# A change to a kernel

A Trainium2 kernel in raw Bass. Each change is traced through the code before it is run; then its result is given, and at the end why.

## The inputs

From the reference program:

~~~python
D_MODEL = 1024
BATCH = 1
SEQ = 512
DEPTH = 1
N_HEADS = 16
N_KV_HEADS = 2
GROUP = N_HEADS // N_KV_HEADS
HEAD_DIM = 64
WINDOW = 128
BLOCK = 128
ATTN_SCALE = 1.0 / math.sqrt(HEAD_DIM)
NEG_INF = -1e30
POOL_WINDOWS = (2, 4, 8, 16)
N_POOL_GROUPS = len(POOL_WINDOWS)
POOL_GROUP = 128
POOL_W = N_POOL_GROUPS * POOL_GROUP
Q_W = N_HEADS * HEAD_DIM
KV_W = N_KV_HEADS * HEAD_DIM
IN_W = Q_W + 2 * KV_W + POOL_W + 2 * D_MODEL
SPLITS = (Q_W, Q_W + KV_W, Q_W + 2 * KV_W, Q_W + 2 * KV_W + POOL_W, Q_W + 2 * KV_W + POOL_W + D_MODEL)
PEER_HEADS = 8
N_KEYS = 128
N_EXPERTS = N_KEYS * N_KEYS
D_KEY = 256
D_HALF = D_KEY // 2
PEER_TOPK = 16
PEER_CHUNK = 128
EPS = 1e-5
MIX_WIDTH = D_MODEL
RWKV_WIDTH = MIX_WIDTH // 2
RWKV_HEAD_DIM = 64
RWKV_HEADS = RWKV_WIDTH // RWKV_HEAD_DIM
RWKV_DECAY_LORA = 64
RWKV_AAA_LORA = 64
RWKV_GATE_LORA = 128
RWKV_GN_EPS = 64e-5
GLA_WIDTH = MIX_WIDTH - RWKV_WIDTH
GLA_HEADS = 4
GLA_DV = GLA_WIDTH // GLA_HEADS
GLA_DK = GLA_DV // 2
def setup_inputs(seed=0):
    out = dict(first_inputs(seed))
    for name, value in second_inputs(seed + 1).items():
        if name != "x":
            out[name + "_2"] = value
    return out
def setup_inputs(seed=0):
    import zlib
    import numpy as np
    out = dict(_drawn_inputs(seed))
    spreads = {}
    factors = {'attn_sinks': 7.405, 'rwkv_ln_b_2': 6.218, 'gla_a_up_2': 3.82, 'ple_gate_b_2': 8.0}
    for name, (base, spread) in spreads.items():
        noise = np.random.default_rng([zlib.crc32(name.encode()), seed]).standard_normal(out[name].shape)
        drawn = base * np.exp(spread * noise) if base else spread * noise
        out[name] = __import__('jax').numpy.asarray(drawn.astype(out[name].dtype))
    for name, factor in factors.items():
        out[name] = (out[name] * factor).astype(out[name].dtype)
    return out
~~~

## The kernel

This version passes the check below. Parts that the changes do not touch are left out, as marked.

~~~python
from contextlib import ExitStack
import numpy as np
import concourse.bass as bass
from concourse import mybir
F32 = mybir.dt.float32
F32R = mybir.dt.float32r
U32 = mybir.dt.uint32
ALU = mybir.AluOpType
ACT = mybir.ActivationFunctionType
AXX = mybir.AxisListType.X
P = 128
T = 512
D = 1024
DC = D // P
# ... lines 15 to 18 left out
NH, NKV, HD = 16, 2, 64
QC = NH * HD // P
NB = T // P
SCALE = HD ** -0.5
NEG = -1e30
PW = (2, 4, 8, 16)
PH = 8
# ... lines 26 to 34 stand in the diff
RC = 4
GP = 2
FFC = 2816 // P
class Count:
    def __init__(self, sem, base=0, per=0, i=0):
        self.sem, self.start, self.n, self.per, self.i = sem, base, 0, per, i
    def inc(self, ins):
        ins.then_inc(self.sem, 1)
        self.n += 1
# ... lines 44 to 47 left out
class Dense:
    def __init__(self, ctx, nc, ps, weights):
        def sem(name):
            return ctx.enter_context(nc.semaphore(name))
# ... lines 52 to 57 left out
        self.high, self.split, self.used = sem("weights_high_done"), sem("weights_split"), sem("weights_used")
        self.free = [sem(f"accumulator_read{k}") for k in range(BANK)]
        self.slots = 0
# ... lines 61 to 82 left out
class Cursor:
    def __init__(self, dense):
        self.d, self.slots, self.units = dense, dense.slots, dense.units
    def advance(self, slots, units=0):
        self.slots += slots
        self.units += units
# ... lines 89 to 94 left out
    def high(self, act, i, j, per):
        m, d = self.slots + j + SPLIT, self.d
        if isinstance(i, int) and i * per + m >= d.total:
            return
        act.wait_ge(d.loaded[m % RAW], i * (per * 16 // RAW) + (m // RAW + 1) * 16)
        act.wait_ge(d.used, i * per + (self.slots + j + 1))
        act.activation(d.hi[:, m % SPLIT, :], d.raw[:, m % RAW, :], ACT.Copy).then_inc(d.high, 1)
# ... lines 102 to 108 left out
    def run(self, eng, step, turns, per):
        if turns > 1 and self.slots + turns * per + LEAD <= self.d.total:
            with eng.Fori(0, turns) as i:
                for j in range(per):
                    step(eng, i, j, per)
        else:
            for i in range(turns):
                for j in range(per):
                    step(eng, i, j, per)
        self.advance(turns * per)
# ... lines 119 to 121 left out
        at = (self.slots + j) % SPLIT
# ... lines 123 to 125 left out
    def multiply(self, pe, turns, rhs, kts, rhs_wait=None):
        per = len(kts) * BANK
        with pe.Fori(0, turns) as i:
            for k in range(BANK):
                self.free_wait(pe, i, k)
                done = 0
                for j, kt in enumerate(kts):
                    n = k * len(kts) + j
                    self.slot_wait(pe, i, n, per)
                    for t in range(kt):
                        if rhs_wait is not None and k == 0:
                            rhs_wait(done)
                        mm = product(pe, self.d.acc[k], self.weights(n), t, rhs(done), done == 0, done == sum(kts) - 1)
                        done += 1
                    mm.then_inc(self.d.used, 1)
        self.advance(turns * per, turns * BANK)
# ... lines 142 to 154 left out
    def one(self, pe, s, rhs, rhs_wait=None):
        u, at = self.units + s, (self.slots + s) % SPLIT
# ... lines 157 to 182 left out
        def sem(n):
            return ctx.enter_context(nc.semaphore(n))
        self.sq, self.sum, self.rstd_ok, self.full, self.high, self.low = (sem(n) for n in (
            "norm_squares", "norm_summed", "norm_rstd", "norm_scaled", "norm_high", "norm_low"))
        self.squared, self.added, self.reduced = ([sem(f"{n}{w}") for w in range(2)] for n in (
            "norm_chunk_squared", "norm_chunk_added", "norm_total_reduced"))
# ... lines 189 to 191 left out
        self.ps, self.mean, self.eps = ps, mean, eps
        self.n, self.r, self.splits, self.uses = 0, 0, 0, [0, 0]
    def square(self, act, k, src):
        at = self.n + k
# ... lines 196 to 201 left out
        at = self.n + k
# ... lines 203 to 229 left out
    def root(self, act, eps, bank, nth=0):
# ... lines 231 to 239 left out
        at = DC * self.splits
# ... lines 241 to 268 left out
def pair(ctx, nc, name, chunks):
    return tuple(ctx.enter_context(nc.sbuf_tensor(f"{name}_{part}", [P, chunks, T], F32R)) for part in ("high", "low"))
# ... lines 271 to 307 left out
    where, at = {}, 0
# ... lines 309 to 311 left out
    return where, np.ascontiguousarray(np.concatenate([v for _, v in parts], 1))
# ... lines 313 to 318 left out
    n, _, k = t.shape
    return t.reshape(n * k // D, D // k, P, k).transpose(0, 2, 1, 3).reshape(n * k // D, P, D)
def layout_constants():
# ... lines 322 to 328 left out
    ident = np.eye(P, dtype=np.float32)
    iota = np.broadcast_to(np.arange(P, dtype=np.float32)[None, :], (P, P))
    ones = np.ones((P, P), np.float32)
    half = np.kron(np.eye(2), np.ones((64, 64))).astype(np.float32)
    s, t = (np.arange(P) % C)[:, None], np.arange(C)[None, :]
    upper = (s < t).astype(np.float32)
    upper_eq = (s <= t).astype(np.float32)
    levels = []
    m = 1
    while m < C:
# ... lines 339 to 348 stand in the diff
        at += v.shape[1]
    return where, np.ascontiguousarray(np.concatenate([v for _, v in parts], 1).astype(np.float32))
class Kernel:
    def __init__(self, nc):
        self.nc, self.spent = nc, []
    def semaphore(self, name):
# ... lines 355 to 360 left out
def first_mixer(nc, k, dram):
    dense, norm, par, h, ps, consts = k.dense, k.norm, k.par, k.h, k.ps, k.consts
    with ExitStack() as ctx:
        def sb(name, shape, dt=F32):
            return ctx.enter_context(nc.sbuf_tensor(name, shape, dt))
        sem = k.semaphore
# ... lines 367 to 370 left out
        keys = sb("keys_by_channel", [P, P + T])
        vals = sb("values_by_token", [P, NB + 1, P])
# ... lines 373 to 376 left out
        xn = pair(ctx_xn, nc, "mix_in_1", DC)
        vt = ctx_xn.enter_context(nc.sbuf_tensor("values_by_channel", [P, T], F32))
        zeroed, turned = sem("pool_engine_zeroed"), sem("values_turned")
        x_in = [sem(f"x_loaded{n}") for n in range(4)]
        with nc.Block() as block:
            @block.sync
            def _(sp):
                for n in range(4):
                    sp.dma_start(h[:, 2 * n:2 * n + 2, :], dram["x"][:, 2 * n:2 * n + 2, :]).then_inc(x_in[n], 16)
                    if n == 0:
                        sp.dma_start(par.tile, dram["params"]).then_inc(k.boot, 16)
                        sp.dma_start(consts.tile, dram["consts"][:, consts.first:]).then_inc(k.boot, 16)
                w = dense.cursor()
                dense.load_first(sp)
                sp.dma_start(cm[:, :, :], dram["consts"][:, 0:2 * 2 * P].rearrange("p (b n) -> p b n", b=2)).then_inc(k.boot, 16)
                sp.dma_start(gw[:, :, :], dram["w_group"]).then_inc(k.boot, 16)
                w.run(sp, w.load, 3, BANK)
                w.run(sp, w.load, 1, 2)
# ... lines 395 to 402 stand in the diff
                w.run(pool, w.low, 1, 2)
            @block.scalar
            def _(act):
# ... lines 406 to 415 left out
                def gemm_out(dst, bias, func):
                    with act.Fori(0, 2) as i:
                        for n in range(BANK):
                            w.high(act, i, n, BANK)
                            w.full_wait(act, i, n)
                            act.activation(dst(i * BANK + n), dense.acc[n], func,
# ... lines 422 to 428 stand in the diff
                    act.activation(zp[:, n, 16:], dense.acc[n], ACT.Identity,
                                   bias=par("b_pool")[:, n:n + 1]).then_inc(dense.free[n], 1)
                w.advance(BANK, BANK)
                for n, (dst, bias) in enumerate(((keys[:, P:], "b_k"), (vt[:, :], "b_v"))):
                    w.high(act, 0, n, 2)
                    w.full_wait(act, 0, n)
                    act.activation(dst, dense.acc[n], ACT.Identity, bias=par(bias)).then_inc(dense.free[n], 1)
# ... lines 436 to 468 left out
        group_done, group_out, group_split, rounded, split, merged, added, gated = (sem(n) for n in (
            "pool_group_product", "pool_group_scaled", "pool_group_split", "merge_high", "merge_low", "gates_merged",
            "residual_added", "gate_activated"))
        G = len(PW)
# ... lines 473 to 560 left out
def attention(nc, k, q, keys, vals, masks, zp, yp, xn, ga, gp):
    dense, ps, par, consts = k.dense, k.ps, k.par, k.consts
    STEPS, GATES, AHEAD = NB * QC, 2 * DC, 2
    PART = DC * GATES // STEPS
    GATE, SCORE, TURNED, OUT = 0, 2, 6, 7
    with ExitStack() as ctx:
        def sb(name, shape, dt=F32):
            return ctx.enter_context(nc.sbuf_tensor(name, shape, dt))
        sem = k.semaphore
        s = sb("scores", [P, 2, 2, 2 * P])
        e = sb("probabilities", [P, 2, 2, 2 * P])
        pt = sb("probabilities_transposed", [P, 4 * P])
        mx, nm, su, es, den, rc = (sb(n, [P, 2 * STEPS]) for n in (
# ... lines 574 to 577 left out
        inv_in, scored, scaled, chain, negmax, exps, probs, turned, copied, mixed, out, pooled = (
# ... lines 579 to 582 left out
        def score_bank(n):
            return SCORE + 2 * (n % 2)
        def gate_bank(j):
            return ps[:, GATE + j % 2, :]
        def rows(half):
# ... lines 588 to 593 stand in the diff
                sp.dma_start(inv[:, :, :], k.dram["inv_count"]).then_inc(inv_in, 16)
                sp.wait_ge(k.boot, 64)
# ... lines 596 to 599 left out
            def _(pool):
# ... lines 601 to 603 left out
                src, first = zp, 0
                for n, dst in enumerate((w1, w2, w1, w2)):
# ... lines 606 to 609 left out
                    src, first = dst, n % 2
# ... lines 611 to 622 left out
            def _(pe):
                w = dense.cursor()
                def scores(n):
                    c = n % QC
# ... lines 627 to 634 stand in the diff
                    if first == 0:
                        if j >= 2:
# ... lines 637 to 646 left out
                for n in range(STEPS):
                    b = n // QC
                    pe.wait_ge(probs, n + 1)
# ... lines 650 to 656 stand in the diff
                    mm.then_inc(turned, 1)
                    if n + 2 < STEPS:
                        scores(n + 2)
                    if n + AHEAD < STEPS:
                        gate_part(n + AHEAD)
# ... lines 662 to 672 stand in the diff
                sinks = par("sinks")
                dve.tensor_scalar(nsink[:, :], sinks, -1.0, None, ALU.mult).then_inc(chain, 1)
                link = Count(chain, 1)
                def scale_and_max(n):
# ... lines 677 to 687 stand in the diff
                def normalise(n):
                    r = slice(2 * n, 2 * n + 2)
                    dve.wait_ge(exps, 4 * (n + 1))
                    link.inc(dve.tensor_tensor(den[:, r], su[:, r], es[:, r], ALU.add))
# ... lines 692 to 699 stand in the diff
                    normalise(n)
                    if n + 2 < STEPS:
                        scale_and_max(n + 2)
            @block.scalar
            def _(act):
                w = dense.cursor()
                def exp(n):
# ... lines 707 to 713 stand in the diff
                def gate_out(j):
                    dst, bias = (ga, par("b_ga")) if j < DC else (gp, par("b_gp"))
# ... lines 716 to 719 left out
                    act.activation(dst[:, j % DC, :], gate_bank(j), ACT.Identity,
                                   bias=bias[:, j % DC:j % DC + 1]).then_inc(gate_read, 1)
                exp(0)
                exp(1)
# ... lines 724 to 730 stand in the diff
                        gate_out((n + AHEAD + 1) * PART // DC - 1)
                    act.wait_ge(mixed, n + 1)
                    act.activation(q[:, n % QC, block_of(n)], ps[:, OUT, 0:P], ACT.Copy).then_inc(out, 1)
# ... lines 734 to 740 stand in the diff
    AR, CR = 4, 2
    def __init__(self, ctx, nc, k, dram):
        sem = k.semaphore
        self.k, self.dram = k, dram
        self.ut = NE // P
        self.act_out = ctx.enter_context(nc.sbuf_tensor("expert_activation", [P, 2, TD], F32))
        self.gelu, self.product, self.read = sem("expert_activated"), sem("table_product"), sem("table_bank_read")
        self.a_stored = [sem(f"activation_stored{n}") for n in range(2)]
        self.t_stored = [sem(f"table_stored{n}") for n in range(2)]
# ... lines 750 to 759 stand in the diff
    QT, GI8 = 4, 8
    with ExitStack() as ctx:
        xn = pair(ctx, nc, "expert_in", DC)
        sel = ctx.enter_context(nc.sbuf_tensor("choices", [P, 3, T], F32))
        ex = Experts(ctx, nc, k, dram)
        rows = Rows(ctx, nc, k, dram, xn, sel)
# ... lines 766 to 770 left out
        with ExitStack() as middle:
            stage = middle.enter_context(nc.sbuf_tensor("table_stage", [P, 2, NK, TB], F32))
        with ExitStack() as late:
            g = late.enter_context(nc.sbuf_tensor("table_group", [P, 2, NTB, GI8, TB], F32))
            a_in = late.enter_context(nc.sbuf_tensor("activation_in", [P, ex.AR, TD], F32))
            co = tuple(late.enter_context(nc.sbuf_tensor(f"coefficients_{part}", [P, ex.CR, TD], F32R)) for part in ("high", "low"))
        table_in = dram["table"].rearrange("b p (g n) -> g p b n", g=NK // GI8)
# ... lines 778 to 788 stand in the diff
                rank.sync(sp)
                w = dense.cursor()
                w.advance(BASE, BASE)
# ... lines 792 to 799 left out
                w.advance(ex.CH * ex.CHS)
                with sp.Fori(0, ex.TBL) as i:
# ... lines 802 to 818 stand in the diff
                            sp.wait_ge(ex.a_stored[r], 16 * (ex.AR // 2) + 16)
                        for r in range(ex.AR):
                            sp.dma_start(a_in[:, r, :], ACTS[r]).then_inc(ex.a_in[r], 16)
                w.advance(ex.END)
                for r in range(2):
                    sp.wait_ge(ex.a_stored[r], 16 * (ex.ut // 2) + 16)
# ... lines 825 to 853 left out
            def _(pe):
# ... lines 855 to 870 left out
                w.advance(ex.CH * ex.CHS)
                pick.tensor_done(pe)
# ... lines 873 to 881 stand in the diff
                                pe.wait_ge(ex.weighted, n + 1)
                                pe.wait_ge(ex.read, n + 1)
                                for t in range(QT):
# ... lines 885 to 901 left out
                with pe.Fori(1, ex.ut // 16 - 1) as ii:
                    down(ii, False, 16)
                end = ex.ut // 16 - 1
                down(end, False, 16 - SPLIT)
                pe.wait_ge(ex.coef, end * 16 + 16)
# ... lines 907 to 913 stand in the diff
                            mm.then_inc(dense.used, 1)
                    if c < DC - 1:
                        mm.then_inc(ex.summed, 1)
                pe.wait_ge(ex.added, 2)
# ... lines 918 to 920 left out
            def _(act):
# ... lines 922 to 931 left out
                def up(i, per, s, j):
                    w.high(act, i, j, per)
                    act.wait_ge(ex.a_stored[s % 2], i * (per * 8) + (16 * (s // 2) + 16))
                    act.activation(ex.act_out[:, s % 2, :], bank(s), ACT.Gelu).then_inc(ex.gelu, 1)
                with act.Fori(0, ex.CH) as i:
# ... lines 937 to 939 left out
                            pick.scalar_exp(act, i)
# ... lines 941 to 966 stand in the diff
                    norm.chunk_square(act, 0, c, h[:, c, :])
                    norm.chunk_square(act, 1, c, h[:, c, :], k.par("g_final")[:, c:c + 1])
                for j in range(16 - SPLIT, 16):
                    w.high(act, 0, j, 16)
            @block.vector
            def _(dve):
# ... lines 973 to 988 left out
                steps = NTB * ex.STEPS
                pick.copied_wait(dve)
                for n in range(ex.RING):
                    onehots(n)
# ... lines 993 to 1027 stand in the diff
                w.advance(ex.ut)
                for c in range(DC):
                    if c < DC - 1:
                        dve.wait_ge(ex.summed, c + 1)
                    else:
                        dve.wait_ge(dense.used, w.slots)
                    dve.tensor_tensor(h[:, c, :], h[:, c, :], ps[:, c, :], ALU.add).then_inc(ex.added, 1)
                    if c > 1:
                        norm.chunk_add(dve, 1, c - 1)
                norm.chunk_add(dve, 1, DC - 1)
        norm.close(roots=1, splits=1, totals=(1, 1))
# ... lines 1039 to 1046 stand in the diff
        self.k, self.xn, self.sel = k, xn, sel
        self.u_rows = dram["u_rows"]
# ... lines 1049 to 1055 stand in the diff
        self.turned, self.copied, self.chosen, self.numbered, self.indexed, self.used, self.activated, self.weighed = (
# ... lines 1057 to 1080 stand in the diff
            return self.k.ps[:, 2, j * self.N:(j + 1) * self.N]
        dve.wait_ge(self.chosen, 1)
# ... lines 1083 to 1085 left out
        dve.tensor_tensor(self.number[:, :], self.number[:, :], choices(1), ALU.add).then_inc(self.numbered, 1)
# ... lines 1087 to 1089 left out
    def gather(self, pool):
        for n in range(2 * self.N):
            table, s = divmod(n, self.N)
            if s == 0:
                pool.wait_ge(self.indexed, table + 1)
            if n >= self.R:
                pool.wait_ge(self.used, n - self.R + 1)
            pool.indirect_dma_start(self.ring[:, n % self.R, :], None, self.v_rows if table else self.u_rows,
                                    bass.IndirectOffsetOnAxis(ap=self.index[:, table, s:s + 1], axis=0)
                                    ).then_inc(self.loaded[n % self.R], 16)
    def row(self, dve, n):
        dve.wait_ge(self.loaded[n % self.R], 16 * (n // self.R + 1))
# ... lines 1102 to 1110 stand in the diff
        act.activation(self.coef[:, :], self.coef[:, :], ACT.Gelu).then_inc(self.activated, 1)
    def weigh(self, dve):
        dve.wait_ge(self.activated, 1)
        dve.tensor_tensor(self.coef[:, :], self.coef[:, :], self.weight[:, :], ALU.mult).then_inc(self.weighed, 1)
# ... lines 1115 to 1131 stand in the diff
        dve.memset(spare[:, :], 0.0)
        for m in range(rows):
            link.inc(dve.max(val(m, part), values(m)))
        link.wait(dve)
        dve.memset(spare[:, :], 0.0)
        for m in range(rows):
            ins = dve.max_index(idx(m, part), val(m, part), values(m))
# ... lines 1139 to 1148 left out
class Choose:
    LINKS = 5 * PH + 10
    def __init__(self, ctx, nc, k, rank, sel):
        def sb(name, shape, dt=F32):
            return ctx.enter_context(nc.sbuf_tensor(name, shape, dt))
        self.k, self.rank, self.sel = k, rank, sel
# ... lines 1155 to 1161 left out
        self.ex = sb("weight_exp", [P, PH, TK])
        self.sm = sb("weight_sum", [P, PH])
        self.rs = sb("weight_reciprocal", [P, PH])
        self.chain, self.shifted, self.exped, self.picked, self.turned, self.out = (k.semaphore(n) for n in (
            "choose_chain", "weights_shifted", "weights_exp", "picks_ready", "picks_transposed", "choices_copied"))
    def tensor(self, pe, b):
        ps, consts = self.k.ps, self.k.consts
# ... lines 1169 to 1187 left out
        consts, v, ix = self.k.consts, self.rank.v, self.rank.ix
        cand, hit, fv, fi, pick, ex = self.cand, self.hit, self.fv, self.fi, self.pick, self.ex
# ... lines 1190 to 1229 left out
class RankKeys:
    M = 2 * PH
    TURNS = 2 * PH // BANK
    LINKS = 5 * NB + 1
    def __init__(self, ctx, nc, k, dram, xn):
        def sb(name, shape, dt=F32):
            return ctx.enter_context(nc.sbuf_tensor(name, shape, dt))
        M = self.M
        self.k, self.dram, self.xn = k, dram, xn
        self.keys = sb("sub_keys", [P, M, NK])
# ... lines 1240 to 1245 left out
        self.loaded, self.scored, self.copied, self.ranked, self.chain = (k.semaphore(n) for n in (
            "sub_keys_loaded", "key_scores_product", "key_scores_copied", "keys_ranked", "rank_chain"))
# ... lines 1248 to 1261 left out
        k, M, xn, keys, qy = self.k, self.M, self.xn, self.keys, self.qy
        dense, norm, ps = k.dense, k.norm, k.ps
# ... lines 1264 to 1292 left out
        k, M, qy, sc = self.k, self.M, self.qy, self.sc
        dense, norm, ps = k.dense, k.norm, k.ps
# ... lines 1295 to 1351 left out
    dense, norm, par, h = k.dense, k.norm, k.par, k.h
    rounded, split, scaled, added = (k.semaphore(n) for n in ("mixed_high", "mixed_low", "projection_scaled", "mixer_added"))
# ... lines 1354 to 1398 left out
def add_scaled(dve, norm, u, gain, h, scaled, added, after=lambda c: None):
# ... lines 1400 to 1412 left out
    dense, norm, par, h, ps, consts = k.dense, k.norm, k.par, k.h, k.ps, k.consts
    R, K, V, W, A, G, LOW = 0, RC, 2 * RC, 3 * RC, 3 * RC + 1, 3 * RC + 2, 3 * RC + 3
# ... lines 1415 to 1417 left out
        def sb(name, shape, dt=F32):
            return ctx.enter_context(nc.sbuf_tensor(name, shape, dt))
        sem = k.semaphore
        xn = pair(ctx, nc, "mix_in_2", DC)
        z = sb("rwkv_z", [P, LOW, T])
        keep, part = sb("shift_keep", [P, LOW]), sb("shift_part", [P, LOW])
# ... lines 1424 to 1441 left out
        summed, final = sem("mean_squares_joined"), sem("final_rms_ready")
# ... lines 1443 to 1454 left out
        GROUPS = (range(0, 3), range(3, 7), range(7, 11), range(11, 15))
# ... lines 1456 to 1698 left out
                    dve.tensor_tensor_scan(cum[:, u % 2, :], consts("chunk_start"), lw[:, u, :], 0.0,
                                           ALU.mult, ALU.add).then_inc(cumd, 1)
# ... lines 1701 to 1716 left out
        self.ps = k.ps[:, number, :]
        self.made = k.semaphore(f"{scan}_bank{number}_made")
        self.read = k.semaphore(f"{scan}_bank{number}_read")
# ... lines 1720 to 1723 left out
        return n, sum(r for _, r in self.uses[:n]), self.uses[n][1]
# ... lines 1725 to 1729 left out
        _, before, own = self.place(name)
# ... lines 1731 to 1733 left out
        self.ps = ps[:, number, :]
        self.made, self.read = k.semaphore(f"{name}_made"), k.semaphore(f"{name}_read")
# ... lines 1736 to 1744 left out
    consts, norm = k.consts, k.norm
# ... lines 1746 to 1748 left out
    HALVES = (slice(0, C), slice(C, 2 * C))
    with ExitStack() as ctx:
        def sb(name, shape, dt=F32):
            return ctx.enter_context(nc.sbuf_tensor(name, shape, dt))
        sem = k.semaphore
# ... lines 1754 to 1767 left out
        zeroed = sem("state_zeroed")
# ... lines 1769 to 1771 left out
        first = [sem(f"X_transposed_first_level{g}") for g in range(2)]
# ... lines 1773 to 1775 left out
        levels = range(1, LV)
# ... lines 1777 to 1835 left out
                        pool.tensor_tensor(XT[:, i % 2, half(g), :], XT[:, i % 2, half(g), :], mask("eye2"),
                                           ALU.add).then_inc(ready[g], 1)
# ... lines 1838 to 2108 left out
    ps, par, consts, y = k.ps, k.par, k.consts, ys
    with ExitStack() as ctx:
        def sb(name, shape, dt=F32):
            return ctx.enter_context(nc.sbuf_tensor(name, shape, dt))
        sem = k.semaphore
# ... lines 2114 to 2172 left out
        def sb(where, name, shape):
            return where.enter_context(nc.sbuf_tensor(name, shape, F32))
        self.k, self.dram = k, dram
# ... lines 2176 to 2234 left out
        par, la, t1, ends, MID = self.k.par, self.la, self.t1, self.ends, self.MID
# ... lines 2236 to 2256 left out
                dve.tensor_tensor_scan(la[:, u, :], self.k.consts("chunk_start"), t1[:, u, :], 0.0,
                                       ALU.mult, ALU.add).then_inc(self.summed, 1)
# ... lines 2259 to 2295 left out
    consts = k.consts
    U, H = 2 * GP, GP
    with ExitStack() as ctx:
        def sb(name, shape, dt=F32):
            return ctx.enter_context(nc.sbuf_tensor(name, shape, dt))
        sem = k.semaphore
# ... lines 2302 to 2305 left out
        zeroed = sem("gla_block_diagonals_zeroed")
# ... lines 2307 to 2423 left out
    ps, par, consts = k.ps, k.par, k.consts
# ... lines 2425 to 2462 left out
    dense, norm, par, h = k.dense, k.norm, k.par, k.h
# ... lines 2464 to 2516 left out
    dense, norm, par, h = k.dense, k.norm, k.par, k.h
# ... lines 2518 to 2520 left out
        def sb(name, shape):
            return ctx.enter_context(nc.sbuf_tensor(name, shape, F32))
        u, e = sb("ffn_out", [P, DC, T]), sb("embedding", [P, DC, T])
        s = sb("embedding_gate", [P, 2, T])
        pt = sb("embedding_in", [P, PC, T])
        pp = pair(ctx, nc, "embedding_in_split", PC)
        hp = f[0][:, 0:DC, :], f[1][:, 0:DC, :]
        loaded, prounded, psplit, scaled, added, rounded, split, gated, escaled, eadded, stored = (k.semaphore(n) for n in (
            "embedding_loaded", "embedding_high", "embedding_low", "ffn_out_scaled", "ffn_added", "residual_high",
            "residual_low", "embedding_gated", "embedding_scaled", "embedding_added", "output_stored"))
# ... lines 2531 to 2671 left out
        def sb(name, shape, dt=F32):
            return ctx.enter_context(nc.sbuf_tensor(name, shape, dt))
# ... lines 2674 to 2754 left out
~~~

## The check

Each version is built for the chip and then run in the instruction-level simulator with its race detector on. The run must end, and the outputs must be finite and agree with the reference within bounds. A version can fail by a data race, a semaphore race, a deadlock, NaN or inf, wrong values, a read of memory that it has not written, or a refusal by the build. The simulator fills memory that was never written with NaN and refuses most reads of bytes that still belong to an earlier tile. The race detector takes semaphore waits and drains, with what follows from them, as order. Queue order serves between TensorE's matmuls and transposes, except in the row-tile case below; on another engine it does not order a compute instruction's write after an earlier compute instruction's read, whatever the distance. It also counts as data races, when nothing orders them, two engines on one PSUM bank and 32-partition quadrant, reads included; two matmuls from different row tiles of one tiling mode into one bank and quadrant; and two Pool instructions in which different Q7 cores both read or both write the same 16 partitions, the cores being counted from each operand's start partition. A wait on an engine's compute instruction covers its earlier compute instructions. Most reads of SBUF or PSUM bytes last written under another tensor's name are refused, padding included.

## Change 1, to the kernel above

~~~diff
--- before.py
+++ after.py
@@ -26,9 +26,9 @@
 NK = 128
 TK = 16
 NE = NK * NK
-GT = 64
+GT = 96
 TD = T - GT
-TB = 56
+TB = 52
 NTB = TD // TB
 C = 64
 NCH = T // C
@@ -339,10 +339,11 @@
         levels.append(((s // (2 * m) == t // (2 * m)) & (s % (2 * m) < m) & (t % (2 * m) >= m)).astype(np.float32))
         m *= 2
     eye2 = (s == t).astype(np.float32)
+    eye4 = (np.arange(P)[:, None] % 32 == np.arange(32)[None, :]).astype(np.float32)
     start = np.broadcast_to((np.arange(T) % C != 0).astype(np.float32)[None, :], (P, T))
     parts = [("mask", np.concatenate([mask0, mask], 1)), ("inv_count", inv), ("ident", ident),
              ("iota", iota), ("ones", ones), ("mean", ones / D), ("half", half), ("upper", upper), ("upper_eq", upper_eq),
-             ("eye2", eye2), ("levels", np.concatenate(levels, 1)), ("chunk_start", start)]
+             ("eye2", eye2), ("eye4", eye4), ("levels", np.concatenate(levels, 1)), ("chunk_start", start)]
     where, at = {}, 0
     for name, v in parts:
         where[name] = (at, v.shape[1])
@@ -395,8 +396,6 @@
             @block.gpsimd
             def _(pool):
                 w = dense.cursor()
-                pool.memset(keys[:, 0:P], 0.0).then_inc(zeroed, 1)
-                pool.memset(vals[:, 0, :], 0.0).then_inc(zeroed, 1)
                 pool.memset(zp[:, :, 0:16], 0.0).then_inc(zeroed, 1)
                 dense.low_first(pool)
                 w.run(pool, w.low, 3, BANK)
@@ -422,7 +421,7 @@
                                            bias=bias[:, bass.ds(i * BANK + n, 1)]).then_inc(dense.free[n], 1)
                     w.advance(2 * BANK, 2 * BANK)
                 gemm_out(lambda m: q[:, m, :], par("b_q"), ACT.Identity)
-                act.wait_ge(zeroed, 3)
+                act.wait_ge(zeroed, 1)
                 for n in range(BANK):
                     w.high(act, 0, n, BANK)
                     w.full_wait(act, 0, n)
@@ -588,6 +587,10 @@
             return slice(half * HD, (half + 1) * HD)
         def block_of(n):
             return slice(n // QC * P, (n // QC + 1) * P)
+        def blocks(n):
+            return range(0 if n >= QC else 1, 2)
+        def seen(n):
+            return slice(blocks(n)[0] * P, 2 * P)
         with nc.Block() as block:
             @block.sync
             def _(sp):
@@ -627,8 +630,8 @@
                     if n >= 2:
                         pe.wait_ge(scaled, n - 1)
                     for half in range(2):
-                        mm = pe.matmul(ps[:, score_bank(n) + half, 0:2 * P], q[rows(half), c, block_of(n)],
-                                       keys[rows(half), n // QC * P:n // QC * P + 2 * P], start=True, stop=True)
+                        mm = pe.matmul(ps[:, score_bank(n) + half, seen(n)], q[rows(half), c, block_of(n)],
+                                       keys[rows(half), (n // QC + blocks(n)[0]) * P:(n // QC + 2) * P], start=True, stop=True)
                     mm.then_inc(scored, 1)
                 def gate_part(n):
                     j, first = n * PART // DC, n * PART % DC
@@ -650,7 +653,7 @@
                     if n:
                         pe.wait_ge(copied, n)
                     for half in range(2):
-                        for kb in range(2):
+                        for kb in blocks(n):
                             at = half * 2 + kb
                             mm = pe.transpose(ps[:, TURNED, at * P:(at + 1) * P], e[:, n % 2, half, kb * P:(kb + 1) * P],
                                               consts("ident"))
@@ -662,11 +665,11 @@
                     pe.wait_ge(copied, n + 1)
                     if n:
                         pe.wait_ge(out, n)
-                    for kb in range(2):
+                    for kb in blocks(n):
                         for half in range(2):
                             at = half * 2 + kb
                             mm = pe.matmul(ps[rows(half), OUT, 0:P], vals[:, b + kb, rows(half)],
-                                           pt[:, at * P:(at + 1) * P], start=(kb == 0), stop=(kb == 1))
+                                           pt[:, at * P:(at + 1) * P], start=(kb == blocks(n)[0]), stop=(kb == 1))
                     mm.then_inc(mixed, 1)
             @block.vector
             def _(dve):
@@ -677,11 +680,11 @@
                     r, h = slice(2 * n, 2 * n + 2), slice(n % QC * 2, n % QC * 2 + 2)
                     dve.wait_ge(scored, n + 1)
                     dve.scalar_tensor_tensor(
-                        out=s[:, n % 2, :, :], in0=ps[:, score_bank(n):score_bank(n) + 2, 0:2 * P], scalar=SCALE,
-                        in1=masks[:, int(n >= QC):int(n >= QC) + 1, :].to_broadcast([P, 2, 2 * P]),
+                        out=s[:, n % 2, :, seen(n)], in0=ps[:, score_bank(n):score_bank(n) + 2, seen(n)], scalar=SCALE,
+                        in1=masks[:, int(n >= QC):int(n >= QC) + 1, seen(n)].to_broadcast([P, 2, len(blocks(n)) * P]),
                         op0=ALU.mult, op1=ALU.add).then_inc(scaled, 1)
                     dve.wait_ge(scaled, n + 1)
-                    link.inc(dve.tensor_reduce(mx[:, r], s[:, n % 2, :, :], AXX, ALU.max))
+                    link.inc(dve.tensor_reduce(mx[:, r], s[:, n % 2, :, seen(n)], AXX, ALU.max))
                     link.wait(dve)
                     dve.scalar_tensor_tensor(out=nm[:, r], in0=mx[:, r], scalar=-1.0, in1=nsink[:, h],
                                              op0=ALU.mult, op1=ALU.min).then_inc(negmax, 1)
@@ -692,8 +695,8 @@
                     link.wait(dve)
                     link.inc(dve.reciprocal(rc[:, r], den[:, r]))
                     link.wait(dve)
-                    dve.tensor_tensor(e[:, n % 2, :, :], e[:, n % 2, :, :],
-                                      rc[:, r, None].to_broadcast([P, 2, 2 * P]), ALU.mult).then_inc(probs, 1)
+                    dve.tensor_tensor(e[:, n % 2, :, seen(n)], e[:, n % 2, :, seen(n)],
+                                      rc[:, r, None].to_broadcast([P, 2, len(blocks(n)) * P]), ALU.mult).then_inc(probs, 1)
                 scale_and_max(0)
                 scale_and_max(1)
                 for n in range(STEPS):
@@ -707,7 +710,7 @@
                     act.wait_ge(negmax, n + 1)
                     for half in range(2):
                         j, head = 2 * n + half, n % QC * 2 + half
-                        act.activation(e[:, n % 2, half, :], s[:, n % 2, half, :], ACT.Exp, bias=nm[:, j:j + 1],
+                        act.activation(e[:, n % 2, half, seen(n)], s[:, n % 2, half, seen(n)], ACT.Exp, bias=nm[:, j:j + 1],
                                        accum_out=su[:, j:j + 1]).then_inc(exps, 1)
                         act.activation(es[:, j:j + 1], par("sinks")[:, head:head + 1], ACT.Exp,
                                        bias=nm[:, j:j + 1]).then_inc(exps, 1)
@@ -724,7 +727,8 @@
                 gate_out(0)
                 for n in range(STEPS):
                     act.wait_ge(turned, n + 1)
-                    act.activation(pt[:, :], ps[:, TURNED, :], ACT.Copy).then_inc(copied, 1)
+                    by_half = (x.rearrange("p (h n) -> p h n", h=2)[:, :, seen(n)] for x in (pt[:, :], ps[:, TURNED, :]))
+                    act.activation(*by_half, ACT.Copy).then_inc(copied, 1)
                     if n + 2 < STEPS:
                         exp(n + 2)
                     if (n + AHEAD + 1) * PART % DC == 0 and n + AHEAD < STEPS:
@@ -734,7 +738,7 @@
         dense.close(GATES, 0)
 class Experts:
     CH, CHS = 4, 10
-    TBL, TBS = 4, 18
+    TBL, TBS, BLK = 2, 36, 4
     END = 16
     STEPS = TB // 4
     RING = 4
@@ -750,10 +754,10 @@
         self.made, self.weighted = sem("onehots_made"), sem("onehots_weighted")
         self.a_in = [sem(f"activation_loaded{n}") for n in range(self.AR)]
         self.g_in = [sem(f"table_group_loaded{n}") for n in range(2)]
-        self.part, self.coef, self.summed, self.added = (sem(n) for n in (
-            "coefficient_parts", "coefficients_ready", "expert_sums_ready", "expert_sums_added"))
+        self.part, self.high, self.coef, self.summed, self.added = (sem(n) for n in (
+            "coefficients_multiplied", "coefficients_rounded", "coefficients_ready", "expert_sums_ready", "expert_sums_added"))
     def steps_after(self, q):
-        n = self.TBS // 2
+        n = self.TBS // self.BLK
         return range(q * self.STEPS // n, (q + 1) * self.STEPS // n)
 def experts(nc, k, dram):
     dense, norm, ps, h, consts = k.dense, k.norm, k.ps, k.h, k.consts
@@ -778,11 +782,11 @@
         ACTS, BASE = dram["acts"], rank.M
         TABLE0 = ex.CH * ex.CHS
         END0 = TABLE0 + ex.TBL * ex.TBS
-        HALF_S = ex.TBS // 2
+        BLOCK_S = ex.TBS // ex.BLK
         def bank(s):
             return ps[:, s % 2, 0:TD]
         def table_steps(i, par, q):
-            return [(st, par * ex.STEPS + st, i * (2 * ex.STEPS) + par * ex.STEPS + st) for st in ex.steps_after(q)]
+            return [(st, par * ex.STEPS + st, i * (ex.BLK * ex.STEPS) + par * ex.STEPS + st) for st in ex.steps_after(q)]
         with nc.Block() as block:
             @block.sync
             def _(sp):
@@ -802,17 +806,17 @@
                     for j in range(ex.TBS):
                         w.load(sp, i, j, ex.TBS)
                         store(i, ex.TBS, TABLE0 + j)
-                        if j % HALF_S == HALF_S - 1:
-                            par = j // HALF_S
-                            sp.wait_ge(ex.read, i * (2 * ex.STEPS) + ((par + 1) * ex.STEPS + ex.RING))
-                            sp.dma_start(dram["table"][i * 2 + par], stage[:, par, :, :]).then_inc(ex.t_stored[par], 16)
+                        if j % BLOCK_S == BLOCK_S - 1:
+                            par = j // BLOCK_S
+                            sp.wait_ge(ex.read, i * (ex.BLK * ex.STEPS) + ((par + 1) * ex.STEPS + ex.RING))
+                            sp.dma_start(dram["table"][i * ex.BLK + par], stage[:, par % 2, :, :]).then_inc(ex.t_stored[par % 2], 16)
                 w.advance(ex.TBL * ex.TBS)
                 for j in range(ex.END):
                     w.load(sp, 0, j, ex.END)
                     store(0, 0, END0 + j)
                     if j == ex.END // 2:
                         for par in range(2):
-                            sp.wait_ge(ex.t_stored[par], 16 * ex.TBL + 16)
+                            sp.wait_ge(ex.t_stored[par], 16 * (NTB // 2) + 16)
                         for b in range(NTB):
                             sp.dma_start(g[:, 0, b, :, :], table_in[0, :, b]).then_inc(ex.g_in[0], 16)
                         for r in range(2):
@@ -873,9 +877,9 @@
                 rows.turn_choices(pe)
                 pe.sem_inc(ex.product, ex.RING)
                 with pe.Fori(0, ex.TBL) as i:
-                    for par in range(2):
-                        for q in range(HALF_S):
-                            j = par * HALF_S + q
+                    for par in range(ex.BLK):
+                        for q in range(BLOCK_S):
+                            j = par * BLOCK_S + q
                             up(i, ex.TBS, TABLE0 + j, j)
                             for st, at, n in table_steps(i, par, q):
                                 u = at % ex.RING
@@ -907,7 +911,7 @@
                 w.slot_wait(pe, end, 15, 16)
                 rows.sums_wait(pe)
                 for c in range(DC):
-                    rows.add_halves(pe, c)
+                    rows.add_parts(pe, c)
                     for j in range(16 - SPLIT, 16):
                         mm = product(pe, ps[:, c, GT:T], w.weights(j), c, chunk(co, j % ex.CR), False, j == 15)
                         if c == DC - 1:
@@ -941,26 +945,41 @@
                     pick.scalar(act, i)
                 w.advance(ex.CH * ex.CHS)
                 with act.Fori(0, ex.TBL) as i:
-                    for par in range(2):
-                        act.wait_ge(ex.t_stored[par], i * 16 + 16)
-                        for q in range(HALF_S):
-                            j = par * HALF_S + q
+                    for par in range(ex.BLK):
+                        act.wait_ge(ex.t_stored[par % 2], i * (16 * (ex.BLK // 2)) + (16 * (par // 2) + 16))
+                        for q in range(BLOCK_S):
+                            j = par * BLOCK_S + q
                             up(i, ex.TBS, TABLE0 + j, j)
                             for st, at, n in table_steps(i, par, q):
                                 u = at % ex.RING
                                 act.wait_ge(ex.product, n + (ex.RING + 1))
-                                act.activation(stage[:, par, :, st * QT:(st + 1) * QT],
+                                act.activation(stage[:, par % 2, :, st * QT:(st + 1) * QT],
                                                ps[:, 4 + u, :].rearrange("p (t i) -> p i t", t=QT),
                                                ACT.Copy).then_inc(ex.read, 1)
                 w.advance(ex.TBL * ex.TBS)
                 for j in range(ex.END):
                     up(0, 0, END0 + j, j)
-                    if j == 1:
+                    if j == ex.END - 2:
                         rows.activate(act)
                 w.advance(ex.END)
-                w.run(act, w.high, ex.ut // 16 - 1, 16)
+                def rounded(ii, j):
+                    o = j % ex.CR
+                    act.wait_ge(ex.part, ii * 16 + (j + 1))
+                    act.wait_ge(dense.used, ii * 16 + (w.slots + j + 1 - ex.CR))
+                    act.activation(co[0][:, o, :], a_in[:, j % ex.AR, :], ACT.Copy).then_inc(ex.high, 1)
+                for j in range(ex.CR):
+                    rounded(0, j)
+                with act.Fori(0, ex.ut // 16 - 1) as ii:
+                    for j in range(16):
+                        w.high(act, ii, j, 16)
+                        rounded(ii, j + ex.CR)
+                w.advance(ex.ut - 16)
+                end = ex.ut // 16 - 1
                 for j in range(16 - SPLIT):
                     w.high(act, 0, j, 16)
+                    act.wait_ge(ex.part, end * 16 + (j + ex.CR + 1))
+                    act.wait_ge(dense.used, w.slots + j + 1)
+                    act.activation(co[0][:, j % ex.CR, :], a_in[:, (j + ex.CR) % ex.AR, :], ACT.Copy).then_inc(ex.high, 1)
                 norm.preload(act)
                 for c in range(DC):
                     act.wait_ge(ex.added, c + 1)
@@ -993,35 +1012,41 @@
                 w.advance(TABLE0)
                 dve.wait_ge(dense.split, w.slots + SPLIT)
                 for i in range(ex.TBL):
-                    for par in range(2):
-                        for q in range(HALF_S):
-                            j = (i * 2 + par) * HALF_S + q
+                    for par in range(ex.BLK):
+                        for q in range(BLOCK_S):
+                            j = (i * ex.BLK + par) * BLOCK_S + q
                             w.low(dve, 0, j, END0 - TABLE0)
                             for _, _, n in table_steps(i, par, q):
                                 if n + ex.RING < steps:
                                     onehots(n + ex.RING)
-                            if j < rows.N:
-                                rows.dot(dve, j)
+                            rows.dot(dve, j)
                 w.advance(ex.TBL * ex.TBS)
+                dots = ex.TBL * ex.TBS
                 for j in range(ex.END):
                     w.low(dve, 0, j, ex.END)
+                    for s in range(dots + 2 * j, min(dots + 2 * j + 2, rows.N)):
+                        rows.dot(dve, s)
                     if j == ex.END - 1:
                         rows.weigh(dve)
                 w.advance(ex.END)
                 def by_block(x):
                     return x.rearrange("p (b t) -> p b t", b=NTB)
-                for n in range(ex.ut):
+                def multiply(n):
                     ii, j = n // 16, n % 16
-                    par, r, o = j // GI8, j % ex.AR, j % ex.CR
+                    par, r = j // GI8, j % ex.AR
                     if j % GI8 == 0:
                         dve.wait_ge(ex.g_in[par], ii * (16 * NTB) + 16 * NTB)
                     dve.wait_ge(ex.a_in[r], ii * (16 * 16 // ex.AR) + (16 * (j // ex.AR) + 16))
-                    dve.wait_ge(dense.used, w.slots + n + 1 - ex.CR)
-                    tile, gt = a_in[:, r, :], g[:, par, :, j % GI8, :]
-                    dve.tensor_tensor(by_block(co[0][:, o, :]), by_block(tile), gt, ALU.mult).then_inc(ex.part, 1)
-                    dve.tensor_tensor(by_block(tile), by_block(tile), gt, ALU.mult).then_inc(ex.part, 1)
-                    dve.wait_ge(ex.part, 2 * n + 2)
-                    dve.tensor_tensor(co[1][:, o, :], tile, co[0][:, o, :].bitcast(F32), ALU.subtract).then_inc(ex.coef, 1)
+                    dve.tensor_tensor(by_block(a_in[:, r, :]), by_block(a_in[:, r, :]), g[:, par, :, j % GI8, :],
+                                      ALU.mult).then_inc(ex.part, 1)
+                multiply(0)
+                for n in range(ex.ut):
+                    if n + 1 < ex.ut:
+                        multiply(n + 1)
+                    o = n % ex.CR
+                    dve.wait_ge(ex.high, n + 1)
+                    dve.tensor_tensor(co[1][:, o, :], a_in[:, n % ex.AR, :], co[0][:, o, :].bitcast(F32),
+                                      ALU.subtract).then_inc(ex.coef, 1)
                     if n >= SPLIT:
                         w.low(dve, 0, n - SPLIT, ex.ut)
                     rows.add_rows(dve, n, ex.ut)
@@ -1039,8 +1064,9 @@
         dense.close(BASE, BASE)
         dense.close(2 * ex.ut, 0)
 class Rows:
-    R, N = 4, P // 2
-    HALVES = (slice(0, GT), slice(GT, 2 * GT))
+    R = 4
+    GROUPS = ((0, 64), (64, 32))
+    N = sum(width for _, width in GROUPS)
     def __init__(self, ctx, nc, k, dram, xn, sel):
         def sb(name, shape, dt=F32):
             return ctx.enter_context(nc.sbuf_tensor(name, shape, dt))
@@ -1049,7 +1075,7 @@
         self.v_rows = dram["weights"].rearrange("s p d -> (s p) d")
         self.v_first = dram["v_slot"] * P
         self.ring = sb("expert_rows", [P, self.R, D])
-        self.x = sb("inputs_by_token_then_row_sums", [P, D])
+        self.x = sb("inputs_by_token_then_row_sums", [P, len(self.GROUPS), D])
         self.index = sb("row_numbers", [P, 2, self.N], U32)
         self.number = sb("row_numbers_f32", [P, self.N])
         self.weight, self.coef = sb("row_weights", [P, self.N]), sb("row_coefficients", [P, self.N])
@@ -1057,24 +1083,38 @@
             k.semaphore(n) for n in ("inputs_turned", "inputs_copied", "choices_turned", "rows_numbered", "rows_indexed",
                                      "row_used", "rows_activated", "rows_weighed"))
         self.loaded = [k.semaphore(f"row_loaded{r}") for r in range(self.R)]
+    def group(self, s):
+        return next(g for g, (first, width) in enumerate(self.GROUPS) if s < first + width)
+    def same_token(self, g):
+        return self.k.consts(("eye2", "eye4")[g])
     def turn_inputs(self, pe):
-        for c in range(DC):
-            for r in self.HALVES:
-                for part in range(2):
-                    mm = pe.matmul(self.k.ps[r, 2 + c // 4, c % 4 * P:(c % 4 + 1) * P], self.xn[part][:, c, 0:GT].bitcast(F32),
-                                   self.k.consts("ident"), start=part == 0, stop=part == 1)
-            if c % 4 == 3:
+        for g, (first, width) in enumerate(self.GROUPS):
+            for half in range(2):
+                n = 2 * g + half
+                if n == 3:
+                    pe.wait_ge(self.copied, 1)
+                for c in range(4 * half, 4 * half + 4):
+                    for part in range(2):
+                        tokens = self.xn[part][:, c, None, first:first + width].to_broadcast([P, P // width, width])
+                        mm = pe.matmul(self.k.ps[:, self.bank(n), c % 4 * P:(c % 4 + 1) * P], tokens.bitcast(F32),
+                                       self.k.consts("ident"), start=part == 0, stop=part == 1)
                 mm.then_inc(self.turned, 1)
+    def bank(self, n):
+        return (2, 3, 7, 2)[n]
     def copy_inputs(self, act):
-        for n in range(2):
+        for n in range(4):
             act.wait_ge(self.turned, n + 1)
-            act.activation(self.x[:, n * T:(n + 1) * T], self.k.ps[:, 2 + n, :], ACT.Copy).then_inc(self.copied, 1)
+            act.activation(self.x[:, n // 2, n % 2 * T:(n % 2 + 1) * T], self.k.ps[:, self.bank(n), :],
+                           ACT.Copy).then_inc(self.copied, 1)
     def turn_choices(self, pe):
-        pe.wait_ge(self.copied, 1)
+        pe.wait_ge(self.copied, 4)
         for j in range(3):
-            for r in self.HALVES:
-                mm = pe.matmul(self.k.ps[r, 2, j * self.N:(j + 1) * self.N], self.sel[r, j, 0:GT], self.k.consts("eye2")[r, :],
-                               start=True, stop=True)
+            for g, (first, width) in enumerate(self.GROUPS):
+                for p in range(0, P, width):
+                    r = slice(p, p + width)
+                    at = j * self.N + first
+                    mm = pe.matmul(self.k.ps[r, 2, at:at + width], self.sel[r, j, first:first + width], self.same_token(g)[r, :],
+                                   start=True, stop=True)
         mm.then_inc(self.chosen, 1)
     def indices(self, dve):
         def choices(j):
@@ -1102,9 +1142,9 @@
         return self.ring[:, n % self.R, :]
     def dot(self, dve, s):
         if s == 0:
-            dve.wait_ge(self.copied, 2)
+            dve.wait_ge(self.copied, 4)
         row = self.row(dve, s)
-        dve.tensor_tensor_reduce(row, row, self.x[:, :], 1.0, 0.0, ALU.mult, ALU.add,
+        dve.tensor_tensor_reduce(row, row, self.x[:, self.group(s), :], 1.0, 0.0, ALU.mult, ALU.add,
                                  self.coef[:, s:s + 1]).then_inc(self.used, 1)
     def activate(self, act):
         act.wait_ge(self.used, self.N)
@@ -1115,17 +1155,20 @@
     def add_rows(self, dve, n, tiles):
         last = tiles - 8
         for s in range(n * self.N // last, min((n + 1) * self.N // last, self.N)):
+            g = self.group(s)
             dve.wait_ge(self.weighed if s == 0 else self.used, 1 if s == 0 else self.N + s)
-            row, by = self.row(dve, self.N + s), self.coef[:, s:s + 1]
-            if s == 0:
-                ins = dve.tensor_scalar(self.x[:, :], row, by, None, ALU.mult)
+            row, by, x = self.row(dve, self.N + s), self.coef[:, s:s + 1], self.x[:, g, :]
+            if s == self.GROUPS[g][0]:
+                ins = dve.tensor_scalar(x, row, by, None, ALU.mult)
             else:
-                ins = dve.scalar_tensor_tensor(out=self.x[:, :], in0=row, scalar=by, in1=self.x[:, :], op0=ALU.mult, op1=ALU.add)
+                ins = dve.scalar_tensor_tensor(out=x, in0=row, scalar=by, in1=x, op0=ALU.mult, op1=ALU.add)
             ins.then_inc(self.used, 1)
     def sums_wait(self, pe):
         pe.wait_ge(self.used, 2 * self.N)
-    def add_halves(self, pe, c):
-        pe.matmul(self.k.ps[:, c, 0:GT], self.x[:, c * P:(c + 1) * P], self.k.consts("eye2"), start=False, stop=False)
+    def add_parts(self, pe, c):
+        for g, (first, width) in enumerate(self.GROUPS):
+            pe.matmul(self.k.ps[:, c, first:first + width], self.x[:, g, c * P:(c + 1) * P], self.same_token(g),
+                      start=False, stop=False)
 def top16(dve, link, rows, values, val, idx, spare, last=None):
     for r in range(2):
         part = slice(8 * r, 8 * r + 8)
~~~

### Trace

1. Hunks in order.
 - Constants: GT 64→96, TD 448→416, TB 56→52; NTB stays 8.
 - `eye4` [128,32] joins the constants.
 - The Pool memsets of `keys[:, 0:P]` and `vals[:, 0, :]` go; the `zeroed` wait drops 3→1.
 - Attention: `blocks`/`seen` narrow scores, masks, `s`, `e`, transposes, `pt` and the output matmul for n < 8.
 - Experts: TBL/TBS 4,18→2,36 with BLK 4; `stage`, `t_stored`, `read` indices change.
 - Coefficients: the rounding moves to ScalarE with a new semaphore `high`; `part` counts one per tile.
 - Rows: N 64→96, two groups, `x` [P,2,D], banks (2,3,7,2), `turn_choices` in 64- and 32-wide tiles, `add_parts`.

2. Zeroed rows. Does anything still read the unwritten columns? For n=0..7 `blocks(n)` is range(1,2), so scores read keys columns 128:256 and `vals[:, b + kb]` reads block 1. At n=8, n//QC=1, so keys start at column 128 and values at block 1. Column range 0:128 and `vals` block 0 have no printed reader. One increment remains on `zeroed`, from the `zp` memset, and the printed wait asks for 1. Other waits on it are not printed.

3. First-block widths. At n=0 the matmul fills columns 128:256 of banks 2 and 3; the VectorE op reads those, writes `s[..., 128:256]`, and the mask slice is broadcast to [P,2,128]. The reduce and the Exp use the same slice, so `su` sums only those 128. Transposes run at at=1 and 3. Viewing the bank as (h=2, n=256), `seen` selects columns 128:256 and 384:512, exactly at=1 and 3. The output matmul reads those with `start=(kb == 1)`. At n=8 every width is 256 and each is written that turn. `by_half` yields two items, output then input. Dropped keys had mask NEG, so the sum is unchanged in substance.

4. Table indices. STEPS=13, BLOCK_S=9; `steps_after` covers 0..12 without gaps (q=8 gives 11..12). One trip has 52 steps and 52 % 4 = 0, so `at % RING` agrees with n % 4 in the second trip; 104 steps = 416 tokens / 4. Slots: 40+72+16=128. With TABLE0=40 and 36 even, s % 2 is stable, and 36*8=288 equals 18 stores of 16.

5. Stage reuse. ScalarE before block par waits `i * 32 + 16*(par//2) + 16`. Block 0: 16, the same starting value the previous threshold needed. Block 2: 32, after block 0's store. Block 7 (i=1, par=3): 64, covering blocks 1, 3, 5. The final wait 16*4+16=80 equals the old number. Sync's `read` threshold at block 7 is 52+52+4=108, which is 104 reads plus the same base RING. No two stores on one semaphore are in flight together, because block b+2 is written only after block b's count.

6. Coefficient loop. Can it stall? Let B be the first down slot. ScalarE rounds n=0,1 on `part` 1,2; VectorE issues multiply 0 and 1, then subtracts 0, then multiply 2, subtract 1, multiply 3, and waits `high` 3. Rounding 2 needs `used` B+1, which the first down slot gives once `coef` is 1. Middle, n=20: `rounded(1, 4)` asks part 21 and used B+19, tile 0; slot 18 is the last reader of co slot 0. Last: after `advance(112)`, j=13 asks part 128 and used B+126. TensorE runs 14 slots before it asks `coef` 128, so this is met. This takes SPLIT=2, whose line is not printed; the last SPLIT slots read co together and CR is 2, which fits.

7. Orders there. `co[1]` lost its own `used` wait; `dve.wait_ge(ex.high, n + 1)` follows ScalarE's `used` wait, which closes it. `co` may lie over `stage`: ScalarE waits `part`, VectorE had waited `g_in`, and Sync issued that load after `t_stored` 80. The subtract reads a product ordered through part→high. Multiply n+1 needs the reload after subtract n-3, already done; the reload's wait is unprinted, but a wait on `coef` would also cover ScalarE's read. Whether an unprinted line counts `part` cannot be told.

8. Dots. Slots 0..71 run in the table loop, then two per END turn: j=0 gives 72,73; j=11 gives 94,95; j=12 is empty. `activate` at j=14 waits `used` 96: VectorE's j=11 needs only ScalarE work from earlier turns. `weigh` at j=15 follows. Gather: 96 % 4 = 0, so the ring slot holds across tables.

9. `turn_inputs`. Output [128,128] per chunk; the stationary operand is [128,2,64] or [128,4,32] with a zero step, 128 columns, legal as one start and step/count pairs per partition. The Trainium skill does not say whether the builder's matmul accepts a three-dimensional stationary operand; this is an open risk. Bank 2 is rewritten at n=3 after `copied` 1, so after ScalarE's read. Bank 7's later user, the table ring, follows `pe.wait_ge(self.copied, 4)` in `turn_choices`. Bank 7's earlier user and ScalarE's position of `copy_inputs` are not printed.

10. `turn_choices`. Bank 2 is free by `copied` 4; columns reach 288. The 32-wide tiles p=0,32,64,96 each write their own quadrant. Do different row tiles collide? Within the 32 mode no two row tiles share a quadrant; within the 64 mode tile 0 owns quadrants 0-1 and tile 64 owns 2-3. Start 96 is permitted by the TensorEngine page of the Trainium skill. Partition p gets token 64+p%32 and choices (p//32)*32+k: 4*32=128, all choices once.

11. Sums. At s=64 `s == self.GROUPS[g][0]` makes the first write of `x[:, 1]`, replacing the tokens; the earlier wait on `weighed` covers all dot reads, because ScalarE waited `used` 96. `add_parts` writes columns 0:64 and 64:96, disjoint from GT:T = 96:512. The down matmul's bank clear, as before, leaves those bits clear, so the first write overwrites; its flag line is not printed. eye4 sums the four quarters.

12. Space. `x` +4096 and the small Rows tensors +640; `eye4` +128; `stage` −4096; `act_out` −256. Net +512 bytes per partition where stage is live. The total cannot be formed.

13. Weighing: no printed line yields a certain fault. The riskiest new accesses are ScalarE's write of `co[0]`, closed by `act.wait_ge(dense.used, ...)`, and the bank 2 and 7 reuse, closed by the `copied` waits. The residual doubts are the broadcast stationary operand, space, and unprinted banks. The forecast is a pass.

Verdict before the run: it passes the check (chance of passing: 77 in 100).

### Result

The version was refused by the build.

~~~text
AssertionError: matmul: the stationary operand (lhsT) lowers to [[4096, 128], [0, 2], [1, 64]], which must be a [K, M] pattern with exactly one free dimension (got 3 dims including the partition dim); slice or rearrange lhsT so its free dims merge (the compiler back end: "RHS AP can only have one free dimension")
  line 2728, in build: experts(nc, k, dram)
  line 857, in experts: @block.tensor
  line 864, in _: rows.turn_inputs(pe)
  line 1099, in turn_inputs: mm = pe.matmul(self.k.ps[:, self.bank(n), c % 4 * P:(c % 4 + 1) * P], tokens.bitcast(F32),
~~~

## Trying a fix

Step 9 left this as an open risk. In the message, `[0, 2], [1, 64]` is group 0's `P // width` repeats and `width`: two free dimensions where one is allowed. Group 1 would give `[0, 4], [1, 32]`. Separate matmuls per partition range supply the repeats.

~~~diff
--- before.py
+++ after.py
@@ -1095,8 +1095,9 @@
                     pe.wait_ge(self.copied, 1)
                 for c in range(4 * half, 4 * half + 4):
-                    for part in range(2):
-                        tokens = self.xn[part][:, c, None, first:first + width].to_broadcast([P, P // width, width])
-                        mm = pe.matmul(self.k.ps[:, self.bank(n), c % 4 * P:(c % 4 + 1) * P], tokens.bitcast(F32),
-                                       self.k.consts("ident"), start=part == 0, stop=part == 1)
+                    for p in range(0, P, width):
+                        for part in range(2):
+                            tokens = self.xn[part][:, c, first:first + width]
+                            mm = pe.matmul(self.k.ps[p:p + width, self.bank(n), c % 4 * P:(c % 4 + 1) * P],
+                                           tokens.bitcast(F32), self.k.consts("ident"), start=part == 0, stop=part == 1)
                 mm.then_inc(self.turned, 1)
     def bank(self, n):
~~~

Each stationary operand is now a plain slice of 64 or 32 tokens, and the two or four output ranges start at partitions 0, 32, 64 or 96. All 128 rows contract, so no row tiles differ, and each accumulating pair stays in its own quadrants. The `turned` count remains four. The build stopped here, so the unprinted users of bank 7 and the unprinted waits on `part` are still untested; they hold the chance down. Chance of passing: 72 in 100.

The patched version passed the check.

The run confirms the patch under the check, though not on a chip. It cures the fault: the repeats now come from separate output slices, with no added waits. It gives up the single matmul per group, chunk and part; two or four take its place, 96 in all instead of 32. The pass also bears on the forecast's doubts about space, bank 7 and `part`, without showing the left-out lines.

## Why change 1 failed

The deciding rule comes from the message: a stationary operand must be a [K, M] pattern with exactly one free dimension, and a step of 0 cannot merge with the unit step behind it. Before the change, `turn_inputs` met the rule with the plain slice `[:, c, 0:GT]`, issued once per `r in self.HALVES`.

On a chip. The build refuses this version, so no program exists and nothing reaches a chip.

The trace in hindsight. Step 9 went wrong. It worked out the right shapes, then wrote "legal as one start and step/count pairs per partition". That took the general layout of an SBUF operand as the rule for the stationary operand of a matmul, which is narrower.

Step 9 also called this operand "an open risk", and step 13 repeated it among the "residual doubts". It was outweighed in the forecast, although the build meets it before any ordering question can arise. Step 13's "no printed line yields a certain fault" is therefore false: the `tokens` line is printed, and the build refuses the matmul that takes it.

The printed diff gave a hint: the removed lines repeated the matmul over `self.HALVES` with a plain slice, and the new line moved that repetition into `lhsT` as a zero step. The patched version puts it back into the output slices, `ps[p:p + width, ...]`.

The semaphore values of steps 4 to 6 and the 512 bytes of step 12 recount correctly.

To carry over. When a change gives a stationary operand a new access pattern, such as a broadcast in place of repeated matmuls, write out the step and count pairs of `lhsT` and check that its free dimensions merge into one. A zero step ahead of a unit step, each with a count above 1, does not merge, and the build refuses it.
